# A change to a kernel

A Trainium2 kernel in raw Bass. Each change is traced through the code before it is run; then its result is given, and at the end why.

## The inputs

From the reference program:

~~~python
D_MODEL = 2048
BATCH = 1
SEQ = 256
DEPTH = 1
MIX_WIDTH = D_MODEL
DIFF_WIDTH = MIX_WIDTH // 2
MLA_WIDTH = MIX_WIDTH - DIFF_WIDTH
DIFF_HEAD_DIM = 64
DIFF_V_DIM = 2 * DIFF_HEAD_DIM
DIFF_HEADS = DIFF_WIDTH // DIFF_V_DIM
DIFF_ROT_DIM = DIFF_HEAD_DIM // 4
ROPE_THETA = 500000.0
LAMBDA_INIT_STD = 0.1
MLA_V_DIM = 128
MLA_HEADS = MLA_WIDTH // MLA_V_DIM
MLA_NOPE_DIM = 128
MLA_ROPE_DIM = 64
MLA_ROPE_THETA = 10000.0
Q_LORA_RANK = D_MODEL // 4
KV_LORA_RANK = D_MODEL // 8
D_FF = 4 * D_MODEL
Q_BLOCK = 128
NORM_EPS = 1e-6
N_MOD = 6
DIFF_Q_COLS = DIFF_HEADS * 2 * DIFF_HEAD_DIM
DIFF_K_COLS = DIFF_HEADS * 2 * DIFF_HEAD_DIM
DIFF_V_COLS = DIFF_HEADS * DIFF_V_DIM
IN_COLS = DIFF_Q_COLS + DIFF_K_COLS + DIFF_V_COLS + Q_LORA_RANK + KV_LORA_RANK + MLA_ROPE_DIM
FOX_HEADS = 8
FOX_HEAD_DIM = 128
FOX_WIDTH = FOX_HEADS * FOX_HEAD_DIM
NSA_HEADS = 8
NSA_KV_GROUPS = 2
NSA_HPG = NSA_HEADS // NSA_KV_GROUPS
NSA_QK_DIM = 192
NSA_V_DIM = 128
CMP_BLOCK = 32
def setup_inputs(seed=0):
    out = dict(first_inputs(seed))
    for name, value in second_inputs(seed + 1).items():
        if name != "x":
            out[name + "_2"] = value
    return out
def setup_inputs(seed=0):
    import zlib
    import numpy as np
    out = dict(_drawn_inputs(seed))
    spreads = {}
    factors = {'g_norm_mix': 8.0,
     'lambda_q1': 200.0,
     'lambda_k1': 64.0,
     'lambda_q2': 8.0,
     'lambda_k2': 8.0,
     'g_diff_sub': 6.597,
     'g_q_a': 8.0,
     'g_kv_a': 8.0,
     'g_norm_ffn': 3.283,
     'norm_attn_2': 5.527,
     'fox_f_bias_2': 64.0,
     'fox_q_gain_2': 8.0,
     'fox_k_gain_2': 8.0,
     'nsa_q_gain_2': 8.0,
     'nsa_kc_gain_2': 8.0,
     'nsa_ks_gain_2': 8.0,
     'nsa_kw_gain_2': 8.0,
     'cmp_pe_k_2': 8.0,
     'cmp_pe_v_2': 42.794,
     'norm_ffn_2': 4.033}
    for name, (base, spread) in spreads.items():
        noise = np.random.default_rng([zlib.crc32(name.encode()), seed]).standard_normal(out[name].shape)
        drawn = base * np.exp(spread * noise) if base else spread * noise
        out[name] = __import__('jax').numpy.asarray(drawn.astype(out[name].dtype))
    for name, factor in factors.items():
        out[name] = (out[name] * factor).astype(out[name].dtype)
    return out
~~~

## The kernel

This version passes the check below. Parts that the changes do not touch are left out, as marked.

~~~python
from contextlib import ExitStack
import numpy as np
import concourse.bass as bass
from concourse import mybir
F32 = mybir.dt.float32
F32R = mybir.dt.float32r
I32 = mybir.dt.int32
U8 = mybir.dt.uint8
ACT = mybir.ActivationFunctionType
ALU = mybir.AluOpType
AX = mybir.AxisListType.X
P = 128
D = 2048
KD = D // P
T = 256
NT = T // P
CW = 512
RING = 4
# ... lines 19 to 25 left out
QH = 192
# ... lines 27 to 31 left out
FOX_W = 1024
# ... lines 33 to 38 left out
GROUPS, HPG = 2, 4
CMP, STRIDE, NB, HID = 32, 16, 15, 256
# ... lines 41 to 46 left out
GATE_M, GATE_F = 3, 5
FOX_FIRST, FOX_STEP = 5, 4
RAW_FIRST = 38
# ... lines 50 to 58 stand in the diff
CMP_SCORES = (26, 27, 28, 29)
CMP_LOADS = 10
# ... lines 61 to 67 left out
class At:
    def __init__(self, k, m=0, i=0):
        self.k, self.m, self.i = k, m, i
    def __add__(self, d):
        return At(self.k + d, self.m, self.i)
    def times(self, f, base=0):
        return At(self.k * f + base, self.m * f, self.i)
    def slot(self, ring):
        assert self.m % ring == 0
        return self.k % ring
    def round(self, ring):
        return At(self.k // ring, self.m // ring, self.i)
    def val(self, d=0):
        return self.i * self.m + (self.k + d) if self.m else self.k + d
    def known(self):
        return self.m == 0
class Counts:
    def __init__(self):
        self.load = self.half = self.acc = 0
# ... lines 87 to 107 left out
def build(nc, A, out):
    ctx = ExitStack()
    with ctx:
        sems = {}
        def S(name):
            if name not in sems:
                sems[name] = ctx.enter_context(nc.semaphore(name))
            return sems[name]
        def sb(name, shape, dt=F32):
            return ctx.enter_context(nc.sbuf_tensor(name, shape, dt))
        ident = sb("ident", [P, P])
        upper = sb("upper", [P, P])
        ones = sb("ones", [P, P])
        vecA = sb("vecA", [P, P])
        vecB = sb("vecB", [P, 72])
        modT = sb("modT", [P, 96])
        gmod = sb("gmod", [P, 2 * KD])
# ... lines 125 to 130 stand in the diff
        sind = sb("sind", [P, NT, 8])
        dist = sb("dist", [P, CAUSAL])
        cmask = sb("cmask", [P, CAUSAL])
        fbias = sb("fbias", [P, HEADS])
        mxs = sb("mxs", [P, 64])
        sums = sb("sums", [P, 64])
        rcp = sb("rcp", [P, 64])
        x = sb("x_residual", [P, NT, D])
        raw = sb("w_raw", [P, RING, 4, CW])
# ... lines 140 to 153 left out
        c_wide = place("c_wide", [P, KD, 32], F32, 44)
        ada_rows = [place(f"ada_rows{g}", [P, CW], F32, 46 + 2 * g) for g in range(2)]
        lams = place("lams", [P, 4, 64], F32, 40)
        rowsA = place("rowsA", [P, P], F32, 16)
        rowsB = place("rowsB", [96, P], F32, 16.5)
# ... lines 159 to 164 left out
        xs = place("xs", [P, NT, D], F32, 20)
# ... lines 166 to 262 left out
        tp_both = ctx.enter_context(nc.psum_tensor("tp", [P, 2, CW], F32))
        sc_both = ctx.enter_context(nc.psum_tensor("sc", [P, 2, CW], F32))
        tp = [tp_both[:, b, :] for b in range(2)]
        sc = [sc_both[:, b, :] for b in range(2)]
# ... lines 267 to 282 left out
        at = 0
# ... lines 284 to 290 left out
        NROWS = at
        SMALL = 7 + len(row) + 4 + 4
# ... lines 293 to 300 left out
            return slice(lo, lo + 64), qbT[lo:lo + 64, h:h + 2, :], lamb[lo:lo + 64, 9:10]
# ... lines 302 to 314 stand in the diff
                    first_load[nth, q] = at
                    at += 1
                if q in FIRST_MACS[nth]:
                    first_mac[nth, q] = at
                    at += 1
            for j in range(FIRST_TILES[name] // 2):
                first_at[nth, j] = FIRST_ORDER.index((nth, j)) if nth < 2 else first_end[-1] + j
            first_end.append(first_at[nth, FIRST_TILES[name] // 2 - 1] + 1)
        FIRST_HALVES, FIRST_LOADS = first_end[-1], at
        FIRST_RUN = FIRST_ORDER + tuple((nth, j) for nth in range(2, len(FIRST)) for j in range(FIRST_TILES[FIRST[nth][0]] // 2))
        def first_part(nth):
            name, col = FIRST[nth]
# ... lines 327 to 338 left out
        at = 0
        for nth, (kind, c) in enumerate(MERGE):
            merge_first[kind, c], merge_nth[kind, c] = at, nth
# ... lines 342 to 349 stand in the diff
            return L.round(RING).times(16).val(16 + 16 * more)
        hi_done, lo_done, half_used = S("hi_done"), S("lo_done"), S("half_used")
        acc_free = [S(f"acc_free{b}") for b in range(2)]
        tp_full = [S(f"tp_full{b}") for b in range(2)]
        tp_free = [S(f"tp_free{b}") for b in range(2)]
        class Ring:
            def __init__(self, sp):
                self.sp, self.last = sp, []
            def __call__(self, L, dst, src, freed_by, count):
                if len(self.last) == RING:
                    sem, value = self.last.pop(0)
                    self.sp.wait_ge(sem, value.val())
                self.last.append((freed_by, count))
                self.sp.dma_start(dst, src).then_inc(raw_loaded[L.slot(RING)], 16)
# ... lines 364 to 367 left out
        def load_chunk(ring, w, row0, col, width, nk, h, L, between=None):
# ... lines 369 to 394 left out
        def act_halves(act, nk, width, h, L, after=None, where=(), done=0):
# ... lines 396 to 402 left out
        def dve_halves(dve, nk, width, h, L, after=None, where=(), mac=None, done=0):
# ... lines 404 to 437 left out
        def pe_halves(pe, nk, width, h, a, st_hi, st_lo, before=None, after=None, lo_there=None, first_tile=None, done=0):
# ... lines 439 to 450 left out
        def pe_transposes(pe, use, blocks):
            b, r = use.slot(2), use.round(2)
            if not r.known() or r.k:
                pe.wait_ge(tp_free[b], r.val())
# ... lines 455 to 457 left out
            last.then_inc(tp_full[b], 1)
        def uses_before(upto, b):
            return (upto + 1 - b) // 2
        def tp_wait(eng, use):
            eng.wait_ge(tp_full[use.slot(2)], use.round(2).val(1))
            return tp[use.slot(2)], tp_free[use.slot(2)]
        wide_full, wide_free = S("wide_full"), [S(f"wide_free{b}") for b in range(2)]
        def tail_bank(eng, use, u):
            if u % 4 < 2:
                return tp_wait(eng, At(use + 2 * (u // 4) + u % 4))
# ... lines 468 to 471 left out
        def _(sp):
            n = Counts()
            ring = Ring(sp)
            mac_done = S("mac_done")
            macs_so_far = 0
            def ada(m, L):
                group, k = ADA_ORDER[m.k // KD], At(m.k % KD, m.m, m.i)
# ... lines 479 to 489 stand in the diff
                done = At(n.half + first_at[nth, min(2 * q + 2, nk // 2) - 1] + 1)
                if name == "w_in":
                    src = A[name][0][CW * q:CW * q + P * k, col:col + width].rearrange("(k p) n -> p k n", p=P)
                    ring(L, raw[:, L.slot(RING), 0:k, 0:width], src, lo_done, done)
                    return
                w, size, lo, count = {"q_rope": (A["w_q_b"], QH, P, HEADS), "q_nope": (A["w_q_b"], QH, 0, 4),
                                      "k_nope": (A["w_kv_b"], T, 0, 4), "v": (A["w_kv_b"], T, P, 4)}[name]
                src = w[0].rearrange("(k p) (h d) -> p k h d", p=P, d=size)[:, :, col:col + count, lo:lo + CW // count]
                dst = raw[:, L.slot(RING), 0:k, :].rearrange("p k (h d) -> p k h d", h=count)
                ring(L, dst[:, 0], src[:, 0], lo_done, done)
                for row in range(1, k):
                    sp.dma_start(dst[:, row], src[:, row]).then_inc(raw_loaded[L.slot(RING)], 16)
            def weights(w, chunks, nk, row0=0, col0=0, uniform=None, widths={}, macs=0, macs_at_end=False):
# ... lines 503 to 517 left out
                macs_so_far += macs * chunks
            def gate_bias(position, nth):
                group = ADA_ORDER[position]
                sp.wait_ge(S("gate_zero"), nth)
                sp.dma_start(acc_ada[position][0:1, :],
                             A["b_ada"][0][group * D:(group + 1) * D].rearrange("(r c) -> r c", r=1)).then_inc(
                                 S("gate_bias"), 16)
# ... lines 525 to 534 stand in the diff
                    ada_side(macs_so_far)
                    macs_so_far += 1
            for nth in range(len(FIRST)):
                if nth == 2:
                    gate_bias(GATE_M, 1)
                for q in range(-(-FIRST_TILES[FIRST[nth][0]] // 4)):
                    if (nth, q) not in FRONT_WEIGHTS.values():
# ... lines 542 to 569 left out
            for kind, c in MERGE:
                w, col = {"gate_a": (w2, GA0), "gate_b": (w2, GB0), "up_a": (A["w_up_fox_2"][0], 0),
# ... lines 572 to 612 left out
        def _(pool):
            link = Chain(pool, S("pool_order"))
            link(nc.gpsimd.memset(rowsB[:], 0.0))
            pool.sem_inc(S("tables_made"), 1)
            link(nc.gpsimd.memset(ident[:], 0.0))
            nc.gpsimd.affine_select(out=ident[:], in_=ident[:], pattern=[[-1, P]], compare_op=ALU.not_equal, fill=1.0,
                                    base=0, channel_multiplier=1).then_inc(S("tables_made"), 1)
# ... lines 620 to 627 left out
            last.then_inc(S("tables_made"), 1)
# ... lines 629 to 632 left out
            for lo, width, base in ((0, P, 0), (P, T, P)):
                for tile, fill in ((dist, NEG), (cmask, -NEG)):
                    last = nc.gpsimd.affine_select(out=tile[:, lo:lo + width], in_=tile[:, lo:lo + width],
                                                   pattern=[[-1, width]], compare_op=ALU.is_ge, fill=fill, base=base,
# ... lines 637 to 643 stand in the diff
            pool.wait_ge(S("cmp_in"), 1)
            link(nc.gpsimd.iota(distc[:], pattern=[[P, NT], [-STRIDE, NB]], base=1 - CMP, channel_multiplier=1,
# ... lines 646 to 653 left out
        def _(act):
            n = Counts()
            link = Chain(act, S("act_order"))
            act.dma_start(rowsA[0:96, :], A["b_ada"][0].rearrange("(r c) -> r c", c=P)).then_inc(S("rowsA_loaded"), 16)
            act.dma_start(rowsA[96:112, :], A["c"][0].rearrange("(r c) -> r c", c=P)).then_inc(S("rowsA_loaded"), 16)
            act.dma_start(rowsA[112:128, :], A["g_norm_mix"][0].rearrange("(r c) -> r c", c=P)).then_inc(
                S("rowsA_loaded"), 16)
            act.wait_ge(S("vec_made"), 1)
            nc.scalar.activation(stat[:, 0:16], vecA[:, 96:112], ACT.Sigmoid).then_inc(S("c_sigmoid"), 1)
            for t, vec in enumerate(("lambda_q1", "lambda_k1", "lambda_q2", "lambda_k2")):
                act.dma_start(lams[:, t, :], A[vec].partition_broadcast(P).rearrange("p a b -> p (a b)")).then_inc(
                    S("small_loaded"), 16)
            act.dma_start(fbias[:], A["fox_f_bias_2"].partition_broadcast(P).rearrange("p a b -> p (a b)")).then_inc(
# ... lines 667 to 699 left out
            def scaled(tag, chunks):
                for c in chunks:
                    cols = slice(c * CW, (c + 1) * CW)
# ... lines 703 to 709 left out
            def norm_under(tag, squares, made, piece):
                def after(j):
                    if j == 0:
                        nc.scalar.activation(stat[:, 15:16], ident[:, 0:1], ACT.Sqrt)
                    elif j == 1:
                        squares()
                        norm(tag)
                        act.wait_ge(S("mod_made"), made)
                        piece(0)
                        piece(1)
                    else:
                        piece(j)
                        if j == 2:
                            scaled(tag, range(2, 4))
# ... lines 724 to 730 stand in the diff
                        k = 2 * p + kk
                        last = nc.scalar.activation(
                            ttmp[p % 2][:, kk, :], bank[:, kk * T:(kk + 1) * T], ACT.Identity if shift is not None else ACT.Copy,
                            scale=scale[:, k:k + 1], **({"bias": shift[:, k:k + 1]} if shift is not None else {}))
                    last.then_inc(free, 1)
                return piece
# ... lines 737 to 790 left out
            def gained_hi(tag, first_use, gain0):
                def piece(p):
                    bank, _ = tp_wait(act, At(first_use + p))
# ... lines 794 to 798 left out
                return piece
            for c in range(4):
# ... lines 801 to 815 stand in the diff
                for t in range(NT):
                    if name in ("q_nope", "k_nope"):
                        to = (qnT if name == "q_nope" else knT)[:, col + 2 * t:col + 2 * t + 2, :].rearrange("p a b -> p (a b)")
                    elif name == "w_in":
                        to = proj[:, t, col:col + width]
                    else:
                        to = q_rope[:, t, :] if name == "q_rope" else v_tok[:, t, P * col:P * col + CW]
                    nc.scalar.activation(to, acc[nth % 2][:, t, 0:width], ACT.Copy,
                                         scale=MLA_SCALE if name == "q_nope" else 1.0).then_inc(acc_free[nth % 2], 1)
            def heads_turned(u, dst, pair, scale):
                bank, free = tp_wait(act, At(use + u))
# ... lines 827 to 835 left out
            def latent_hi(u, k0, name):
                bank, _ = tp_wait(act, At(use + u))
# ... lines 838 to 842 left out
            def head_step(g):
                h = head_at(g, 4)
                if h is not None:
                    act.wait_ge(S("diff_max"), h + 1)
                    for c in range(2):
                        for t in range(NT):
                            k = 4 * h + 2 * c + t
                            last = nc.scalar.activation(pd[h % 2][:, c, t, :], sc[c][:, t * T:(t + 1) * T], ACT.Exp,
                                                        bias=mxs[:, k:k + 1], accum_out=sums[:, k:k + 1])
                    last.then_inc(S("diff_exp"), 1)
                h = head_at(g, 8)
                if h is not None:
                    bank, free = tp_wait(act, At(use + TURN_USE[h]))
                    if h >= 2:
                        tp_wait(act, At(use + VALUE_USE[h - 2]))
# ... lines 858 to 872 left out
                nc.scalar.activation(q, v, ACT.Sqrt).then_inc(S("o_std"), 1)
# ... lines 874 to 880 stand in the diff
                        act.wait_ge(S("angles_reduced"), 1)
# ... lines 882 to 955 left out
            for i in range(HEADS + 1):
                if i < HEADS:
                    act.wait_ge(S("mla_max"), i + 1)
                    for t in range(NT):
                        k = 2 * i + t
                        last = nc.scalar.activation(pm[i % 2][:, t, :], acc[(i + 1) % 2][:, 0, t * T:(t + 1) * T], ACT.Exp,
                                                    bias=mxs[:, 32 + k:33 + k], accum_out=sums[:, 32 + k:33 + k])
# ... lines 963 to 991 left out
            def last_squares():
# ... lines 993 to 1013 left out
            ffc = 0
# ... lines 1015 to 1022 stand in the diff
                def during_ff2(j):
# ... lines 1024 to 1027 left out
                    elif j == 4 and part == 1:
                        act.wait_ge(S("f_made"), 16)
                        for c in range(4):
                            act.dma_start(gfin[c][:], A["g_final"][c * CW:(c + 1) * CW].partition_broadcast(P)).then_inc(
# ... lines 1032 to 1076 left out
            def square_part(j):
                if 2 <= j < 6:
# ... lines 1079 to 1081 left out
                    t, cols = j % 2, slice((j - 2) // 2 * FOX_W, ((j - 2) // 2 + 1) * FOX_W)
# ... lines 1083 to 1348 left out
            for g, size in enumerate(GRP2):
# ... lines 1350 to 1393 left out
                for s in range(2):
# ... lines 1395 to 1402 left out
                    for at, (pair, is_seven, h0) in enumerate(order):
                        h, L = At(n.half + h0), At(n.load + at)
                        block = raw[:, L.slot(RING)]
                        if not is_seven:
                            for j in range(2):
                                split_hi(act, h + j, L, j, w_hi[:, (h + j).slot(RING)], block[:, 2 * j:2 * j + 2, :])
                                after(h0 + j)
                                if last and h0 + j in (halves - 3, halves - 2):
                                    nth, to, halves_gone = ((0, 0, 1), (1, 2, 3))[h0 + j == halves - 2]
# ... lines 1412 to 1432 left out
        def _(dve):
# ... lines 1434 to 1438 left out
            def scaled(tag, chunks):
                for c in chunks:
                    cols = slice(c * CW, (c + 1) * CW)
                    V.tensor_scalar(xs[:, 1, cols], x[:, 1, cols], stat[:, 7:8], None, ALU.mult).then_inc(
                        S(tag + "_xs1"), 1)
            def norm(tag, between=None):
                dve.wait_ge(S(tag + "_sumsq"), 4)
                token_sums(stat[:, 0:2], 0)
                V.tensor_scalar(stat[:, 2:4], stat[:, 0:2], 1.0 / D, EPS, ALU.mult, ALU.add).then_inc(S(tag + "_var"), 1)
# ... lines 1448 to 1453 left out
            def norm_under(tag, drain, scale, piece):
                def after(j):
                    if j == 0:
                        drain()
                    elif j == 1:
                        norm(tag, scale)
                        scaled(tag, range(2, 4))
                        piece(0)
                        piece(1)
                    else:
                        piece(j)
                return after
            bank, free = tp_wait(dve, At(0))
            V.tensor_copy(vecA[:], bank[:, 0:P]).then_inc(free, 1)
            dve.wait_ge(free, 1)
# ... lines 1469 to 1474 stand in the diff
                position, k = m.k // KD, At(m.k % KD, m.m, m.i)
                a = acc_ada[position]
                dve.wait_ge(raw_loaded[L.slot(RING)], raw_there(L))
                w = raw[:, L.slot(RING)].rearrange("p a b -> p (a b)")
# ... lines 1479 to 1481 left out
                if k.known() and k.k == 0 and position not in (GATE_M, GATE_F):
                    V.tensor_scalar(a[:], w, c_k, None, ALU.mult).then_inc(S("mac_done"), 1)
                else:
                    dve.wait_ge(S("mac_done"), m.val())
                    V.scalar_tensor_tensor(a[:], w, c_k, a[:], ALU.mult, ALU.add).then_inc(S("mac_done"), 1)
            def mod_column(g, use):
                bank, free = tp_wait(dve, At(use))
                link(V.tensor_tensor(modT[:, g * KD:(g + 1) * KD], bank[:, 0:KD], vecA[:, g * KD:(g + 1) * KD], ALU.add))
                dve.sem_inc(free, 1)
# ... lines 1491 to 1516 stand in the diff
            bank, free = tp_wait(dve, At(2))
# ... lines 1518 to 1524 stand in the diff
                    link(V.tensor_tensor(lams[:, 2, :], lams[:, 2, :], lams[:, 3, :], ALU.mult))
                    V.tensor_reduce(lamb[:, 0:1], lams[:, 0, :], AX, ALU.add)
                    V.tensor_reduce(lamb[:, 1:2], lams[:, 2, :], AX, ALU.add).then_inc(S("lambda_dots"), 1)
                elif j == 7:
                    dve.wait_ge(S("lambda_exp"), 1)
                    dve.wait_ge(tp_free[0], 2)
# ... lines 1531 to 1536 left out
            def angles(q):
                turn = (0.25, 0.0)[q]
                link(V.tensor_scalar(angk[:, q], ang[:, 1], float(1 / (2 * np.pi)), turn, ALU.mult, ALU.add))
                link(V.tensor_scalar(angk[:, q], angk[:, q], ROUND, None, ALU.add))
                link(V.tensor_scalar(angk[:, q], angk[:, q], ROUND, None, ALU.subtract))
                link(V.scalar_tensor_tensor(angr[:, q], angk[:, q], -PI2[0], ang[:, 1], ALU.mult, ALU.add))
                link(V.scalar_tensor_tensor(angr[:, q], angk[:, q], -PI2[1], angr[:, q], ALU.mult, ALU.add))
                link(V.scalar_tensor_tensor(angr[:, q], angk[:, q], -PI2[2], angr[:, q], ALU.mult, ALU.add))
                if turn:
                    link(V.tensor_scalar(angr[:, q], angr[:, q], float(np.pi / 2), None, ALU.add))
                link(V.tensor_scalar(angr[:, q], angr[:, q], PI_IN, -PI_IN, ALU.min, ALU.max))
            def positions():
                dve.wait_ge(S("small_loaded"), 16 * SMALL)
                link(V.tensor_copy(pos_f[:], pos_i[:]))
                dve.wait_ge(S("tables_made"), 3)
                for t in range(NT):
                    link(V.tensor_scalar(ang[:, 1, t, :], inv[:], pos_f[:, t:t + 1], None, ALU.mult))
            def split_sbuf(src, hi, lo, done):
                link(V.tensor_copy(hi, src))
# ... lines 1556 to 1562 stand in the diff
                return piece
            def split_piece(src, hi, lo, tag):
# ... lines 1565 to 1612 left out
            def copy_out(dst, nk, widths={}, rstd=None):
                nh, half0, acc0 = -(-nk // 2), n.half, n.acc
                def drain(c):
# ... lines 1616 to 1618 left out
                    to, bank = dst[:, 1, bass.ds(c.times(CW).val(), w)], acc[a.slot(2)][:, 1, 0:w]
# ... lines 1620 to 1624 left out
            def gained_lo(tag, first_use, gain0):
                def piece(p):
# ... lines 1627 to 1633 left out
                    last.then_inc(tp_free[u.slot(2)], 1)
# ... lines 1635 to 1650 left out
            def rope_part(nth):
                col = first_part(nth)[1]
# ... lines 1653 to 1663 stand in the diff
                                ALU.mult, ALU.add).then_inc(S("lat_var"), 1)
            def latent_scaled(k, lo, width):
# ... lines 1666 to 1671 left out
            def latent_lo(u, k0, name, nth):
# ... lines 1673 to 1679 left out
                last.then_inc(tp_free[at.slot(2)], 1)
# ... lines 1681 to 1691 left out
            def head_step(g):
# ... lines 1693 to 1712 left out
                if h is not None:
                    bank, free = tp_wait(dve, At(use + VALUE_USE[h]))
# ... lines 1715 to 1719 left out
                    dve.wait_ge(free, at.round(2).val(1))
                    dve.sem_inc(S("diff_o"), 1)
# ... lines 1722 to 1731 stand in the diff
                    lambdas(3)
                elif g == 15:
# ... lines 1734 to 1762 left out
                head_step(g)
                if g == 69:
# ... lines 1765 to 1772 stand in the diff
                first_step(g)
                if (j % 2 == 1 or nk == 2) and (nth, j // 2) in first_mac:
                    mac(At(macs_so_far), At(n.load + first_mac[nth, j // 2]))
                    macs_so_far += 1
            first_use = use
# ... lines 1778 to 1826 left out
            def add_gated(nk, ready, gate):
                nh, half0, acc0 = nk // 2, n.half, n.acc
                def drain(c):
# ... lines 1830 to 1833 left out
                    cols = bass.ds(c.times(CW).val(), CW)
# ... lines 1835 to 1850 left out
            def last_x1():
                a, cols = At(n.acc - 1), slice(3 * CW, D)
                used = a.round(2).times(2).k
                for t in range(NT):
# ... lines 1855 to 1858 left out
                    V.tensor_tensor(gtmp[t][:], acc[a.slot(2)][:, t, :], gate_m[:, cols], ALU.mult).then_inc(
                        acc_free[a.slot(2)], 1)
                    dve.wait_ge(acc_free[a.slot(2)], used + t + 1)
                    V.tensor_tensor(x[:, t, cols], x[:, t, cols], gtmp[t][:], ALU.add).then_inc(S("x1_last"), 1)
            def ff_scale():
# ... lines 1864 to 1874 left out
            def f_lo_out(c):
                r, cols = c + ffc, bass.ds(c.times(4).val(), 4)
                dve.wait_ge(S("f_hi_done"), r.val(1))
                V.tensor_tensor(f_lo[:, cols, :], hid[:], f_hi[:, cols, :].bitcast(F32), ALU.subtract).then_inc(
# ... lines 1879 to 1885 stand in the diff
                n.acc -= 8
# ... lines 1887 to 1895 left out
                def gained(c):
                    dve.wait_ge(S("gfin_loaded"), 64)
                    dve.wait_ge(S("fin_sumsq"), c + 1)
                    cols = slice(c * CW, (c + 1) * CW)
# ... lines 1900 to 1940 left out
            def finish_x3(j):
                if 2 <= j < 6:
                    t, cols = j % 2, slice((j - 2) // 2 * (D // 2), ((j - 2) // 2 + 1) * (D // 2))
# ... lines 1944 to 2386 left out
            for g, size in enumerate(GRP2):
# ... lines 2388 to 2412 left out
                def gate_and_up(j, first, forms=False):
# ... lines 2414 to 2424 left out
                    def during_up(k):
                        if k == 3 and forms:
                            dve.wait_ge(S("forms_copied"), j.times(2).val(2 * seven_before))
                            nth = bass.ds((j + -1).val(), 1)
                            if j.known() and j.val() > 4:
                                of, hi, to = f_sums[:], sf_more[0][:], sf_more[1][:]
                            else:
                                of, hi, to = f_sums[:].unsqueeze(1), sf_hi[:, nth, :, :], sf_lo[:, nth, :, :]
# ... lines 2433 to 2503 left out
        def _(pe):
            n = Counts()
            MM, TR = nc.tensor.matmul, pe_transposes
            pe.wait_ge(S("tables_made"), 2)
# ... lines 2508 to 2531 stand in the diff
                a, u = acc_ada[g], At(use)
                b = u.slot(2)
                pe.wait_ge(tp_free[b], u.round(2).val())
                pe.wait_ge(S("mac_done"), (g + 1) * KD)
                for k in range(KD):
                    last = MM(tp[b][:, k:k + 1], a[:, k * P:(k + 1) * P], ones[:, 0:1], start=True, stop=True)
                last.then_inc(tp_full[b], 1)
            def ada_part(g, use, k0):
                a, u = acc_ada[g], At(use)
                b = u.slot(2)
                if k0 == 0:
                    pe.wait_ge(tp_free[b], u.round(2).val())
                    pe.wait_ge(S("mac_done"), (g + 1) * KD)
                for k in range(k0, k0 + 4):
                    last = MM(tp[b][:, k:k + 1], a[:, k * P:(k + 1) * P], ones[:, 0:1], start=True, stop=True)
                if k0 == KD - 4:
                    last.then_inc(tp_full[b], 1)
            def grid(src, col):
                return [((slice(0, P), slice(kk * T + t * P, kk * T + (t + 1) * P)),
                         src[:, t, col + kk * P:col + (kk + 1) * P]) for kk in range(2) for t in range(NT)]
# ... lines 2552 to 2597 left out
                n.half += nh * chunks
                n.acc += chunks
# ... lines 2600 to 2613 stand in the diff
            def head_step(g):
                h = head_at(g, 5)
                if h is not None:
                    pe.wait_ge(S("diff_probs"), h + 1)
                    TR(pe, At(use + TURN_USE[h]), grid(pd[h % 2][:, 0], 0))
                h = head_at(g, 8)
                if h is not None:
# ... lines 2621 to 2623 left out
                    pe.wait_ge(tp_free[u.slot(2)], u.round(2).val(1))
                    pe.wait_ge(tp_free[at.slot(2)], at.round(2).val())
# ... lines 2626 to 2630 left out
                    last.then_inc(tp_full[at.slot(2)], 1)
# ... lines 2632 to 2662 left out
            def turned_half(h, b, j, nk, c_h, c_l):
                pe.wait_ge(lo_done, h.val(1))
                slot = h.slot(RING)
                for head in range(4):
                    cols, dst = slice(head * P, (head + 1) * P), acc[b][:, head // 2, head % 2 * T:(head % 2 + 1) * T]
                    for kt in range(2 * j, 2 * j + 2):
                        for n_th, (w, moving) in enumerate(((w_hi, c_h), (w_lo, c_h), (w_hi, c_l))):
                            last = MM(dst, w[:, slot, kt - 2 * j, cols], moving[:, kt, :],
# ... lines 2671 to 2678 stand in the diff
                st_hi, st_lo = ((h_hi, h_lo) if name == "w_in" else (c_hi, c_lo) if name[0] == "q" else
                                (c_hi[:, 4:6, :], c_lo[:, 4:6, :]))
# ... lines 2681 to 2684 left out
                elif g in (64, 65, 70):
                    u = At(use + {64: 17, 65: 18, 70: 24}[g])
                    pe.wait_ge(tp_free[u.slot(2)], u.round(2).val(1))
                if name in ("q_nope", "k_nope"):
# ... lines 2689 to 2700 stand in the diff
            use += 28
            def tail_turn(u, blocks):
                if u % 4 < 2:
                    TR(pe, At(use + 2 * (u // 4) + u % 4), blocks)
# ... lines 2705 to 3210 left out
~~~

## The check

Each version is built for the chip and then run in the instruction-level simulator with its race detector on. The run must end, and the outputs must be finite and agree with the reference within bounds. A version can fail by a data race, a semaphore race, a deadlock, NaN or inf, wrong values, a read of memory that it has not written, or a refusal by the build. The simulator fills memory that was never written with NaN and refuses most reads of bytes that still belong to an earlier tile.

## Change 1, to the kernel above

~~~diff
--- before.py
+++ after.py
@@ -50,9 +50,11 @@
 FIRST = (("w_in", 0), ("w_in", 1024), ("w_in", 2048), ("w_in", 512), ("w_in", 1536), ("w_in", 3072), ("w_in", 2560),
          ("w_in", 3584), ("q_rope", 0), ("q_nope", 0), ("q_nope", 4), ("k_nope", 0), ("k_nope", 4), ("v", 0), ("v", 4))
 FIRST_MACS = 2 * ((2, 3),) + 6 * ((0, 1, 2, 3),) + ((0,), (0,), (0,), (), (0,), (), ())
-FIRST_ORDER = tuple((nth, j) for side in range(2) for nth in range(2) for j in range(4 * side, 4 * side + 4))
-FRONT_WEIGHTS = {0: (0, 0), 3: (0, 1), 8: (1, 0), 12: (1, 1)}
-FRONT_ADA = {0: (1,), 1: (1,), 2: (2,), 3: (1,), 4: (2,), 5: (1,), 6: (2,), 7: (5,)}
+SIDES, SIDE_LOADS = 4, 8
+FIRST_ORDER = tuple((nth, j) for side in range(SIDES) for nth in range(2) for j in (2 * side, 2 * side + 1))
+FRONT_WEIGHTS = {10 * side + at: (nth, side) for side in range(SIDES - 1) for nth, at in ((0, 0), (1, 4))}
+FRONT_ADA = (1, 2, 2, 2)
+MIX_USE = (3, 4, 6, 7, 9, 10, 11, 12)
 FIRST_TILES = {"w_in": KD, "q_rope": 4, "q_nope": 4, "k_nope": 2, "v": 2}
 HEAD_AT = (30, 33, 36, 39, 53, 56, 59, 62)
 UNIT_FIRST, UNIT_STEP = 28, 2
@@ -125,6 +127,7 @@
         cT = sb("cT", [P, KD])
         stat = sb("stat", [P, 16])
         lamb = sb("lamb", [P, 12])
+        both_k = sb("both_k", [P, 2])
         cosm = sb("cosm", [P, NT, 32])
         sinm = sb("sinm", [P, NT, 32])
         cosd = sb("cosd", [P, NT, 8])
@@ -302,13 +305,14 @@
         def fox_unit(g, lag):
             u, rest = divmod(g - FOX_FIRST - lag, FOX_STEP)
             return u if rest == 0 and 0 <= u < HEADS else None
-        first_load, first_mac, ada_load = {}, {}, list(range(KD))
-        for at in range(KD + len(FRONT_WEIGHTS)):
+        first_load, first_mac, ada_load = {}, {}, list(range(SIDE_LOADS))
+        FRONT_LOADS = (SIDES - 1) * SIDE_LOADS + len(FRONT_WEIGHTS)
+        for at in range(FRONT_LOADS):
             if at in FRONT_WEIGHTS:
                 first_load[FRONT_WEIGHTS[at]] = at
             else:
-                ada_load.append(KD + at)
-        at, first_at, first_end = KD + len(FRONT_WEIGHTS), {}, []
+                ada_load.append(SIDE_LOADS + at)
+        at, first_at, first_end = FRONT_LOADS, {}, []
         for nth, (name, col) in enumerate(FIRST):
             for q in range(-(-FIRST_TILES[name] // 4)):
                 if (nth, q) not in first_load:
@@ -342,8 +346,9 @@
             at += MERGE_HALVES[kind]
         MERGE_ALL, MERGE_RUN = at, at + 2 * CMP_LOADS
         raw_loaded = [S(f"raw_loaded{r}") for r in range(RING)]
-        more_rows = {KD + first_load[nth, 0]: FIRST_TILES[name] - 1 for nth, (name, col) in enumerate(FIRST)
+        more_rows = {SIDE_LOADS + first_load[nth, 0]: FIRST_TILES[name] - 1 for nth, (name, col) in enumerate(FIRST)
                      if name != "w_in"}
+        more_rows.update((L, 1) for L in ada_load)
         def raw_there(L):
             more = sum(count for l, count in more_rows.items()
                        if l % RING == L.slot(RING) and (not L.known() or l <= L.k))
@@ -479,11 +484,13 @@
                 src = A["w_ada"][0][bass.ds(k.times(P).val(), P), group * D:(group + 1) * D]
                 ring(L, raw[:, L.slot(RING)].rearrange("p a b -> p (a b)"), src, mac_done, m + 1)
             def ada_side(m):
-                side, k = m // KD, m % KD
-                L, half = At(ada_load[m]), D // 2
-                src = A["w_ada"][0][k * P:(k + 1) * P, 0:2 * D].rearrange("p (s c) -> p s c", s=2)
-                ring(L, raw[:, L.slot(RING)].rearrange("p (s a) b -> p s (a b)", s=2),
-                     src[:, :, side * half:(side + 1) * half], mac_done, At(m + 1))
+                side, k = m // SIDE_LOADS, m % SIDE_LOADS
+                L = At(ada_load[m])
+                src = A["w_ada"][0][2 * k * P:2 * (k + 1) * P, 0:2 * D].rearrange("(k p) (s c) -> p k s c", p=P, s=2)
+                dst = raw[:, L.slot(RING)].rearrange("p (k s) c -> p k s c", k=2)
+                cols = slice(side * CW, (side + 1) * CW)
+                ring(L, dst[:, 0], src[:, 0, :, cols], mac_done, At(m + 1))
+                sp.dma_start(dst[:, 1], src[:, 1, :, cols]).then_inc(raw_loaded[L.slot(RING)], 16)
             def first_weights(nth, q):
                 name, col, width, nk = first_part(nth)
                 L, k = At(n.load + first_load[nth, q]), min(4, nk - 4 * q)
@@ -525,10 +532,10 @@
             for m in range(RING):
                 ada_side(m)
             sp.dma_start(x[:], A["x"][0].rearrange("(t p) d -> p t d", p=P)).then_inc(S("x_loaded"), 16)
-            for m in range(RING, KD):
+            for m in range(RING, SIDE_LOADS):
                 ada_side(m)
-            n.load, macs_so_far = KD, KD
-            for at in range(KD + len(FRONT_WEIGHTS)):
+            n.load, macs_so_far = SIDE_LOADS, SIDE_LOADS
+            for at in range(FRONT_LOADS):
                 if at in FRONT_WEIGHTS:
                     first_weights(*FRONT_WEIGHTS[at])
                 else:
@@ -637,7 +644,7 @@
                                                    channel_multiplier=1)
                     link(last)
             pool.sem_inc(S("tables_made"), 1)
-            pool.wait_ge(S("mod_made"), 2)
+            pool.wait_ge(S("mod_made"), SIDES)
             nc.gpsimd.memset(acc_ada[GATE_M][:], 0.0).then_inc(S("gate_zero"), 1)
             pool.wait_ge(S("mla_pv"), HEADS)
             nc.gpsimd.memset(acc_ada[GATE_F][:], 0.0).then_inc(S("gate_zero"), 1)
@@ -724,7 +731,7 @@
                 return after
             def modulated(tag, first_use, scale, shift):
                 def piece(p):
-                    bank, free = tp_wait(act, At(first_use + p))
+                    bank, free = tp_wait(act, At(first_use[p]))
                     if p >= 2:
                         act.wait_ge(S(tag + "_ready"), p - 1)
                     for kk in range(2):
@@ -801,15 +808,15 @@
                 chunk_squares("mix", c)
             norm("mix")
             scaled("mix", range(2, 4))
-            n.load = KD
+            n.load = SIDE_LOADS
             use = 3
             w7 = {7: IN1 - 7 * CW}
-            mix_piece = modulated("mix", use, gmod[:, 0:KD], modT[:, 0:KD])
+            mix_piece = modulated("mix", MIX_USE, gmod[:, 0:KD], modT[:, 0:KD])
             def first_mix(j):
-                if j % 4 == 0:
-                    act.wait_ge(S("mod_made"), 1 + j // 4)
+                if j % 2 == 0:
+                    act.wait_ge(S("mod_made"), 1 + j // 2)
                 mix_piece(j)
-            use += 8
+            use += 10
             def drained(nth):
                 name, col, width, nk = first_part(nth)
                 act.wait_ge(half_used, n.half + first_end[nth])
@@ -874,7 +881,7 @@
             def first_step(g):
                 if g < 16 and FIRST_RUN[g][0] == 0:
                     first_mix(FIRST_RUN[g][1])
-                if g in (14, 20, 28, 36, 44, 52, 60):
+                if g in (15, 20, 28, 36, 44, 52, 60):
                     drained((g - 12) // 8)
                 elif g in (12, 13):
                     if g == 12:
@@ -1015,8 +1022,8 @@
             for part in range(2):
                 ff_use, ff_half = use + 8 * (part == 0), n.half
                 weights(8, KD, second_parts, late=f_hi_out, macs=0 if part else 2, leave_last=True, macs_at_end=part == 0,
-                        first=norm_under("ff", last_squares, 3,
-                                         modulated("ff", use, gmod[:, KD:2 * KD], modT[:, 3 * KD:4 * KD]))
+                        first=norm_under("ff", last_squares, SIDES + 1,
+                                         modulated("ff", range(use, use + 8), gmod[:, KD:2 * KD], modT[:, 3 * KD:4 * KD]))
                         if part == 0 else None)
                 n.acc -= 8
                 use = ff_use
@@ -1469,6 +1476,8 @@
             dve.sem_inc(S("vec_made"), 1)
             dve.wait_ge(S("c_sigmoid"), 1)
             link(V.tensor_tensor(cT[:], stat[:, 0:16], vecA[:, 96:112], ALU.mult))
+            dve.wait_ge(S("tables_made"), 2)
+            V.tensor_tensor(both_k[:], ident[:, 0:64:32], ident[:, 64:P:32], ALU.add)
             V.tensor_copy(c_wide[:], cT[:].unsqueeze(2).to_broadcast([P, KD, 32])).then_inc(S("front_made"), 1)
             macs_so_far = 0
             def mac(m, L):
@@ -1491,26 +1500,21 @@
             def norm_scale(k, m, g):
                 link(V.scalar_tensor_tensor(gmod[:, k * KD:(k + 1) * KD], modT[:, m:m + KD], 1.0, g, ALU.add, ALU.mult))
                 dve.sem_inc(S("mod_made"), 1)
-            def rows_out(side):
-                dve.wait_ge(S("mac_done"), (side + 1) * KD)
-                V.tensor_copy(ada_rows[side][:], sc[side]).then_inc(S("front_made"), 1)
             def side_made(side):
-                rows_out(side)
-                if side:
+                dve.wait_ge(S("mac_done"), (side + 1) * SIDE_LOADS)
+                V.tensor_copy(ada_rows[side % 2][:], sc[side % 2]).then_inc(S("front_made"), 1)
+                if side == SIDES - 1:
                     dve.wait_ge(S("scale_sums"), 1)
                     bank, free = sc[0], None
                 else:
-                    bank, free = tp_wait(dve, At(1))
-                sums_of = bank[:, 0:KD].rearrange("p (i s j) -> p s i j", s=2, j=2)
-                for g in range(2):
-                    cols = slice(g * KD + 8 * side, g * KD + 8 * side + 8)
-                    to, bias = [v[:, cols].rearrange("p (j i) -> p i j", j=2) for v in (modT, vecA)]
-                    link(V.tensor_tensor(to, sums_of[:, g], bias, ALU.add))
+                    bank, free = tp_wait(dve, At((1, 5, 8)[side]))
+                to, bias = [v[:, 0:2 * KD].rearrange("p (s k) -> p s k", s=2)[:, :, 4 * side:4 * side + 4] for v in (modT, vecA)]
+                link(V.tensor_tensor(to, bank[:, 0:8].rearrange("p (i s) -> p s i", s=2), bias, ALU.add))
                 if free:
                     dve.sem_inc(free, 1)
-                cols = slice(8 * side, 8 * side + 8)
-                link(V.scalar_tensor_tensor(gmod[:, cols], modT[:, KD + 8 * side:KD + 8 * side + 8], 1.0,
-                                            vecA[:, 112 + 8 * side:120 + 8 * side], ALU.add, ALU.mult))
+                cols = slice(4 * side, 4 * side + 4)
+                link(V.scalar_tensor_tensor(gmod[:, cols], modT[:, KD + 4 * side:KD + 4 * side + 4], 1.0,
+                                            vecA[:, 112 + 4 * side:116 + 4 * side], ALU.add, ALU.mult))
                 dve.sem_inc(S("mod_made"), 1)
             norm("mix")
             scaled("mix", range(2, 4))
@@ -1518,7 +1522,7 @@
             V.tensor_copy(vecB[:, 0:NROWS], bank[:, 0:NROWS]).then_inc(free, 1)
             side_made(0)
             macs_so_far = 2 * KD
-            n.load = KD
+            n.load = SIDE_LOADS
             def lambdas(j):
                 if j == 3:
                     link(V.tensor_tensor(lams[:, 0, :], lams[:, 0, :], lams[:, 1, :], ALU.mult))
@@ -1556,7 +1560,7 @@
                 V.tensor_tensor(lo, src, hi.bitcast(F32), ALU.subtract).then_inc(done, 1)
             def modulated(tag, first_use):
                 def piece(p):
-                    u = At(first_use + p)
+                    u = At(first_use[p])
                     dve.wait_ge(tp_free[u.slot(2)], u.round(2).val(1))
                     split_sbuf(ttmp[p % 2][:], h_hi[:, 2 * p:2 * p + 2, :], h_lo[:, 2 * p:2 * p + 2, :],
                                S(tag + "_ready"))
@@ -1653,11 +1657,10 @@
                 dve.wait_ge(acc_free[nth % 2], 2 * (nth // 2) + 2)
                 rope(proj[:, :, col:col + CW].rearrange("p t (h d) -> p t h d", d=64), ROPE_D // 2, cosd, sind, 8, rt)
                 dve.sem_inc(S("diff_roped"), 1)
-            use = 3
-            mix_piece = modulated("mix", use)
+            mix_piece = modulated("mix", MIX_USE)
             def first_mix(j):
                 mix_piece(j)
-            use += 8
+            use = 13
             def latent_variance(k, width):
                 dve.wait_ge(S("lat_squares"), k + 1)
                 V.tensor_scalar(stat[:, 2 * k:2 * k + 2], sums[:, 32 + 2 * k:34 + 2 * k], 1.0 / width, EPS,
@@ -1722,10 +1725,10 @@
             def first_step(g):
                 if g < 16 and FIRST_RUN[g][0] == 0:
                     first_mix(FIRST_RUN[g][1])
-                elif g == 4:
+                elif g == 2:
                     positions()
-                elif g in (5, 6):
-                    angles(g - 5)
+                elif g in (3, 6):
+                    angles(g // 6)
                     if g == 6:
                         dve.sem_inc(S("angles_reduced"), 1)
                 elif g == 7:
@@ -1765,8 +1768,8 @@
                     latent_lo(24, 4, "g_kv_a", 3)
             for g, (nth, j) in enumerate(FIRST_RUN):
                 name, col, width, nk = first_part(nth)
-                if g == 8:
-                    side_made(1)
+                if g in (4, 8, 12):
+                    side_made(g // 4)
                 h, L = At(n.half + g), At(n.load + first_load[nth, j // 2])
                 hi, lo, src = half_places(h, L, j % 2, 2, width)
                 split_lo(dve, h, lo, src, hi)
@@ -1879,7 +1882,7 @@
                     S("f_made"), 1)
             for part in range(2):
                 ff_use = use + 8 * (part == 0)
-                during_ff1 = (norm_under("ff", last_x1, ff_scale, modulated("ff", use))
+                during_ff1 = (norm_under("ff", last_x1, ff_scale, modulated("ff", range(use, use + 8)))
                               if part == 0 else lambda j: x_drain(At(3)) if j == 1 else None)
                 weights(8, KD, square_drain, late=f_lo_out, macs=0 if part else 2, leave_last=True, first=during_ff1,
                         macs_at_end=part == 0)
@@ -2508,24 +2511,23 @@
             pe.wait_ge(S("rowsA_loaded"), 48)
             TR(pe, At(0), [((slice(0, P), slice(0, P)), rowsA[:])])
             def ada_mac(m):
-                side, k, L = m // KD, m % KD, ada_load[m]
-                pe.wait_ge(raw_loaded[L % RING], 16 * (L // RING) + 16)
+                side, k, L = m // SIDE_LOADS, m % SIDE_LOADS, ada_load[m]
+                pe.wait_ge(raw_loaded[L % RING], raw_there(At(L)))
                 for j in range(4):
-                    last = MM(sc[side][32 * j:32 * j + 32, :], c_wide[:, k, :], raw[:, L % RING, j, :],
-                              start=k == 0, stop=k == KD - 1)
+                    last = MM(sc[side % 2][32 * j:32 * j + 32, :], c_wide[:, 2 * k + j // 2, :], raw[:, L % RING, j, :],
+                              start=k == 0, stop=k == SIDE_LOADS - 1)
                 last.then_inc(S("mac_done"), 1)
-            def ada_columns(g, bank):
-                pe.wait_ge(S("front_made"), g + 2)
+            def ada_columns(side, bank):
+                pe.wait_ge(S("front_made"), side + 2)
                 for i in range(4):
-                    last = MM(bank[:, 4 * i:4 * i + 4], ada_rows[g][:, i * P:(i + 1) * P], ident[:, 0:P:32],
+                    last = MM(bank[:, 2 * i:2 * i + 2], ada_rows[side % 2][:, i * P:(i + 1) * P], both_k[:],
                               start=True, stop=True)
                 return last
             pe.wait_ge(S("front_made"), 1)
-            for m in range(KD):
+            for m in range(SIDE_LOADS):
                 ada_mac(m)
-                if m == 10:
-                    pe.wait_ge(S("small_loaded"), 16 * SMALL)
-                    TR(pe, At(2), [((slice(0, P), slice(0, NROWS)), rowsB[0:NROWS, :])])
+            pe.wait_ge(S("small_loaded"), 16 * SMALL)
+            TR(pe, At(2), [((slice(0, P), slice(0, NROWS)), rowsB[0:NROWS, :])])
             ada_columns(0, tp[1]).then_inc(tp_full[1], 1)
             pe.wait_ge(S("tables_made"), 4)
             def ada_sum(g, use):
@@ -2600,14 +2602,14 @@
             def mix_turn(p):
                 for t in range(NT):
                     pe.wait_ge(S(f"mix_xs{t}"), p // 2 + 1)
-                TR(pe, At(3 + p), grid(xs, 2 * p * P))
-            macs_so_far = KD
+                TR(pe, At(MIX_USE[p]), grid(xs, 2 * p * P))
+            macs_so_far = SIDE_LOADS
             def ada_macs(count):
                 nonlocal macs_so_far
                 for _ in range(count):
                     ada_mac(macs_so_far)
                     macs_so_far += 1
-            use = 11
+            use = 13
             def turn_heads(u, col, part):
                 pe.wait_ge(S("diff_roped"), part)
                 TR(pe, At(use + u), grid(proj, col))
@@ -2671,8 +2673,8 @@
                                       start=kt == 0 and n_th == 0 and head % 2 == 0,
                                       stop=kt == nk - 1 and n_th == 2 and head % 2 == 1)
                 last.then_inc(half_used, 1)
+            mix_turn(0)
             mix_turn(1)
-            mix_turn(0)
             ada_macs(1)
             for g, (nth, j) in enumerate(FIRST_RUN):
                 name, col, width, nk = first_part(nth)
@@ -2689,12 +2691,20 @@
                     turned_half(At(n.half + g), nth % 2, j, nk, st_hi, st_lo)
                 else:
                     pe_half(pe, At(n.half + g), nth % 2, j, nk, width, st_hi, st_lo)
-                if nth == 0 and j < 6:
-                    mix_turn(j + 2)
-                if g < 8:
-                    ada_macs(FRONT_ADA[g][0])
-                    if g == 7:
-                        ada_columns(1, sc[0]).then_inc(S("scale_sums"), 1)
+                if g < 4 * (SIDES - 1):
+                    ada_macs(FRONT_ADA[g % 4])
+                    if g % 4 == 3:
+                        side = g // 4 + 1
+                        if side == SIDES - 1:
+                            ada_columns(side, sc[0]).then_inc(S("scale_sums"), 1)
+                        else:
+                            u = At((1, 5, 8)[side])
+                            pe.wait_ge(tp_free[u.slot(2)], u.round(2).val())
+                            ada_columns(side, tp[u.slot(2)]).then_inc(tp_full[u.slot(2)], 1)
+                        for p in (2 * side, 2 * side + 1):
+                            mix_turn(p)
+                        if side < SIDES - 1:
+                            ada_macs(1)
                 first_step(g)
             n.half += FIRST_HALVES
             n.acc += len(FIRST)
~~~

### Trace

1. Hunks in order.
- Constants: SIDES=4, SIDE_LOADS=8, new FIRST_ORDER, FRONT_WEIGHTS, FRONT_ADA, MIX_USE. `FIRST_MACS` is a context line and stays.
- New SBUF tensor `both_k` [128,2] F32, 8 bytes per partition.
- Load numbering: `FRONT_LOADS`, `ada_load`, `first_load`, `first_mac`.
- `more_rows` gains one extra DMA for each load in `ada_load`.
- SP: `ada_side` uses two DMAs for two k rows; the front loop runs over FRONT_LOADS.
- Pool: the gate memset waits for `mod_made` 4.
- ACT: `modulated` takes a list of uses; `first_mix` waits once per side; drain of nth 0 moves from g=14 to g=15; the ff norm waits for SIDES+1.
- DVE: `both_k` is made; `side_made` runs for four sides (tp uses 1, 5, 8, then sc[0]); positions and angles move; side_made sits at g=4, 8, 12.
- PE: `ada_mac`, `ada_columns`, the front order, `mix_turn` uses, and FRONT_ADA in the loop.

2. Constants by hand. FIRST_ORDER gives g0 (0,0), g1 (0,1), g2 (1,0), g3 (1,1), g4 (0,2), g5 (0,3), g6 (1,2), g7 (1,3), g8 (0,4), g9 (0,5), g10 (1,4), g11 (1,5), g12 (0,6), g13 (0,7), g14 (1,6), g15 (1,7). FRONT_WEIGHTS = {0:(0,0), 4:(1,0), 10:(0,1), 14:(1,1), 20:(0,2), 24:(1,2)}, six entries, so FRONT_LOADS = 24+6 = 30. `ada_load` has 8+24 = 32 entries, as the 32 calls of `ada_mac` need.

3. `both_k`. Is its input there, and is it complete before PE reads it? Pool raises `tables_made` to 2 on the affine_select of `ident`, and DVE waits for 2. The first PE read follows `front_made` 2, which a later DVE copy raises; the Trainium skill's page on the tensor engine calls the DVE queue strict FIFO, and the waits of `link` and on `c_sigmoid`-fed work precede that copy. Column 0 is e0+e64, column 1 is e32+e96. The raw layout `"p (k s) c -> p k s c"` makes j = 2k+s, so sc rows 0 and 64 hold s=0 for the two k, and rows 32 and 96 hold s=1. `c_wide[:, 2 * k + j // 2, :]` matches. The sums are right.

4. `side_made` values. `bank[:, 2i:2i+2]` holds (i, s); the target `(s k)` slice 4*side..4*side+4 has k = 4*side+i, and columns side*512+i*128+p are that k. Four sides cover 16. This closes.

5. Semaphore totals of the ring. `raw_there` gives 16*(L//4)+16+16*more, with `l <= L.k`. For m=1, L=1: 16+16 = 32, and two DMAs add 32. For L=4 (slot 0): 32+32 = 64, four DMAs. For L=8, W(0,0), loads 0 and 4 count twice and 8 once: 5*16 = 80; formula 48+32 = 80. This closes. The total of loads up to nth 1, the loads of DVE's macs apart, is 8+30+2, against 16+20+4 before: 40 both times.

6. Transpose banks. Uses 3, 4, 5 (side 1), 6, 7, 8 (side 2), 9, 10, 11, 12 are issued by PE in that order: mix_turn(0), mix_turn(1), g3 gives 5, 6, 7, g7 gives 8, 9, 10, g11 gives 11, 12. Does use 5 at g=3 block? It needs `tp_free[1]` 2, from DVE (use 1) and ACT (use 3, piece 0 at g=0). DVE reaches side_made(1) at g=4, with `mac_done` 16 raised by PE at g=3, before PE needs half 4. This closes.

7. sc banks. m16 writes sc[0] after `ada_columns(1)` waited for `front_made` 3, later than the side 0 copy. m24 writes sc[1] after `front_made` 4, later than the side 1 copy. `ada_rows[0]` is rewritten for side 2 after DVE consumed the side 0 columns through `tp_full[1]`. Placements that overlap `c_wide` or `ada_rows` are left out, so their longer life stays open.

8. PE mac schedule. Before the loop: m0-7, then m8. g0: m9; g1: m10, 11; g2: m12, 13; g3: m14, 15, then m16. g4: m17; g5: 18, 19; g6: 20, 21; g7: 22, 23, then 24. g8: m25; g9: m26, 27; g10: m28, 29; g11: m30, 31. In each trip the macs come after that trip's `pe_half`.

9. What of the DVE macs, with `FIRST_MACS` = `2 * ((2, 3),)` unchanged? The numbering starts at `at = FRONT_LOADS` = 30. For nth=0: q=0, 1, 2 are already in `first_load`; `if q in FIRST_MACS[nth]` with q=2 sets first_mac[0,2] = 30. Then first_load[0,3] = 31, first_mac[0,3] = 32, first_mac[1,2] = 33, first_load[1,3] = 34, first_mac[1,3] = 35.
DVE runs `if (j % 2 == 1 or nk == 2) and (nth, j // 2) in first_mac: mac(...)`. The first hit is (0,5), which is now g=9. It waits with `dve.wait_ge(raw_loaded[L.slot(RING)], raw_there(L))` for L = 8+30 = 38, slot 2.

10. Can load 38 be issued while DVE stands at g=9? `Ring` pops the record of four loads earlier and waits for it. That is L=34, at 26. Loads at 20..29 are W(0,2), m24, m25, m26, W(1,2), m27, m28, m29, m30, m31. So at 26 is m28, freed by `mac_done, At(m + 1)` = 29. Per step 8, PE runs m28 only after `pe_half` of g=10. That half multiplies with the low part in `w_lo`, made by `split_lo(dve, h, lo, src, hi)` of g=10, which stands after the mac of g=9 in the DVE loop. The body of `pe_half` is left out; the sibling `turned_half` waits `lo_done` at `h.val(1)`.

11. Is another source able to raise `mac_done` to 29? Through g=9 PE finishes m0-27, which gives 28. The only other producer is DVE's own mac, and it is the one waiting. Hence a cycle: DVE g=9 waits for load 38; SP waits for `mac_done` 29; PE waits for half 10's low part; DVE has to produce that. Could `raw_loaded[2]` reach its value otherwise? `raw_there(38)` counts every DMA of slot 2 up to 38, and SP issues in order, so nothing substitutes.

12. Does the old order confirm the reading? Formerly first_mac[0,2] = 21, L=37, behind L=33, a mac that PE finished by g=7, and DVE had waited for `mac_done` 32 in side_made(1) at g=8. Now that wait for 32 stands at g=12, while macs fall at g=9 and g=11. Even with the data present, the m=32 `tensor_scalar` would raise `mac_done` among PE's increments, a semaphore race, but it is never reached.

13. Remaining places. Drain of nth 0 at g=15 waits for `half_used` 14, and (0,7) is half 13, so it is covered. The ff norm's wait of 5 equals four sides plus the next `norm_scale`. Pool's wait of 4 comes after the last side.

14. Weighing. The cycle at g=9 rests mostly on printed lines, the wait inside `pe_half` and the body of `split_lo` being left out, and holds on every schedule. The semaphore race of step 12 lies behind it, and the placement question of step 7 is unproven. The forecast is that SP, DVE and PE wait on each other at the tenth half and the run never ends.

Verdict before the run: it deadlocks (chance of passing: 4 in 100).

### Result

The version deadlocked.

~~~text
DeadlockException: Deadlock detected!
simulate(): machine quiescent with 47 timeline(s) still parked — deadlock:
  core 0 I-1423: parked on SemWait { wait: SyncWait { sync_type: semaphore, id: 126, ant_name: Some("mod_made"), wait_mode: sem_ge_imm, wait_value: Some(4), wait_reg: None }, receive_overhead_ns: 35 }
  core 0 I-152: parked on SemWait { wait: SyncWait { sync_type: semaphore, id: 105, ant_name: Some("lo_done"), wait_mode: sem_ge_imm, wait_value: Some(12), wait_reg: None }, receive_overhead_ns: 0 }
  core 0 I-1549: parked on SemWait { wait: SyncWait { sync_type: semaphore, id: 103, ant_name: Some("raw_loaded3"), wait_mode: sem_ge_imm, wait_value: Some(304), wait_reg: None }, receive_overhead_ns: 4 }
  core 0 I-4886: parked on SemWait { wait: SyncWait { sync_type: semaphore, id: 102, ant_name: Some("raw_loaded2"), wait_mode: sem_ge_imm, wait_value: Some(272), wait_reg: None }, receive_overhead_ns: 7 }
[cut]
~~~

## Trying a fix

Step 9 found it: `raw_loaded2` 272 is DVE's wait for load 38. SP parks earlier than step 10 says: load 36 waits for `lo_done` 12, due at g=11. ACT's 304 is load 39, Pool's 4 `mod_made`. DVE's macs must follow `side_made(3)`, which also answers step 12.

~~~diff
--- before.py
+++ after.py
@@ -1775,7 +1775,11 @@
                 split_lo(dve, h, lo, src, hi)
                 first_step(g)
-                if (j % 2 == 1 or nk == 2) and (nth, j // 2) in first_mac:
-                    mac(At(macs_so_far), At(n.load + first_mac[nth, j // 2]))
-                    macs_so_far += 1
+                due = (j // 2,) if j % 2 == 1 or nk == 2 else ()
+                if nth < 2:
+                    due = (2, 3) if j == 7 else ()
+                for mac_q in due:
+                    if (nth, mac_q) in first_mac:
+                        mac(At(macs_so_far), At(n.load + first_mac[nth, mac_q]))
+                        macs_so_far += 1
             first_use = use
             head_variance(1)
~~~

DVE now passes g=9 and g=11 without a mac, so `lo_done` 12 frees load 36. Loads 38 and 40 are consumed at g=13, 41 and 43 at g=15, in SP's order; load 42 needs only `mac_done` 33, load 43 only `lo_done` 14. Mac 32 follows DVE's wait for 32. The totals stay. The left-out placements over `c_wide`, `ada_rows` and `xs`, and the angle buffers written earlier, remain the risk. Chance of passing: 66 in 100.

The patched version passed the check.

The pass bears out that the mac due at g=9 closed the cycle. The mac due at g=11 was never reached; change 1 had it take load 41 before load 40 was taken at g=13, and the patch also restores SP's order there. The pass tests neither that order nor the step 12 race alone, and the patched version was not run on a chip. The patch cures the fault: DVE gives up running those two macs between earlier halves, and all of change 1 stays. That ACT is the engine at "load 39" rests on left-out lines; only the number is recounted. That `split_lo` raises `lo_done` is taken from its use, since its body is left out.

## Why change 1 failed

The deciding rule is in `Ring`: SP issues in order and waits on a slot's former user, so a load cannot pass an earlier wait that needs its own consumer's later work. Change 1 put the weights (1,2) in load 32, which is freed only at `lo_done` 12, and load 36 waits for that ahead of load 38. Before the change the last front weights, (1,1), were freed at `lo_done` 8, and load 37 reused the slot of m29, which PE ran at g=7. These are real semaphore waits, so a chip would hang too (not run).

The trace in hindsight. The verdict was right; step 9 decided it by giving the first mac position 30, which is load 38, and placing it at g=9.

Step 11, "SP waits for `mac_done` 29", is false: SP parks earlier, before load 36 (position 28 of the front loop), on `lo_done` 12. Step 14, "SP, DVE and PE wait on each other", is false: SP and DVE close the cycle alone and PE is only held up.

Step 10 leaned on the omitted `pe_half`; the real cycle does not need it. Step 12's second fault, a DVE `mac_done` increment among PE's, is absent from the patched version, where `side_made(3)` waits for 32 at g=12, before the g=13 macs. Step 7's doubt about placements is eased only by that version's pass.

To carry over. When a change alters the order of the loads or of their consumers in a shared in-order ring, recompute for each remaining consumer which freeing waits the loader meets before that consumer's load, and stop at the earliest one that needs, directly or through another engine, the consumer's own later work.
